# A change to a kernel

A Trainium2 kernel in raw Bass. Each change is traced through the code before it is run; then its result is given, and at the end why.

## The inputs

From the reference program:

~~~python
D_MODEL = 1024
BATCH = 1
SEQ = 1024
DEPTH = 2
DEC_BATCH = 8
DEC_SEQ = 4
PAST_LEN = 4096
PAGE_SIZE = 128
N_MIXERS = 2
N_ATTN_LAYERS = (DEPTH + 1) // 2
N_MLSTM_LAYERS = DEPTH // 2
N_META = 16
EPS = 1e-6
ATT_HEADS = 16
ATT_KV_HEADS = 4
ATT_GROUP = ATT_HEADS // ATT_KV_HEADS
ATT_HEAD_DIM = D_MODEL // ATT_HEADS
WINDOW = 128
ATT_BLOCK = 128
NUM_BUCKETS = 32
MAX_DISTANCE = 128
ML_HEADS = 4
ML_DK = (D_MODEL // 2) // ML_HEADS
ML_DV = D_MODEL // ML_HEADS
ML_CHUNK = 64
GATE_SOFTCAP = 15.0
D_FF = 4 * D_MODEL
kernel_name = "hybrid_swa_sink_mlstm_decoder_step"
~~~

The reference program's inputs, by name, type and shape:

~~~text
x_prompt: float32 [1, 1024, 1024]
x_sample: float32 [8, 4, 1024]
cache_k: float32 [1, 8, 128, 4, 64]
cache_v: float32 [1, 8, 128, 4, 64]
state_C: float32 [1, 8, 4, 128, 256]
state_n: float32 [1, 8, 4, 128]
state_m: float32 [1, 8, 4]
meta_tokens: float32 [16, 1024]
rel_table: float32 [32, 16]
norm_mix: float32 [2, 1024]
norm_mlp: float32 [2, 1024]
attn_w_qkv: float32 [1, 1024, 1536]
attn_q_norm: float32 [1, 64]
attn_k_norm: float32 [1, 64]
attn_sinks: float32 [1, 16]
attn_w_o: float32 [1, 1024, 1024]
mlstm_w_in: float32 [1, 1024, 3072]
mlstm_w_gate: float32 [1, 1024, 8]
mlstm_b_gate: float32 [1, 8]
mlstm_out_norm: float32 [1, 1024]
mlstm_w_out: float32 [1, 1024, 1024]
mlp_w_up: float32 [2, 1024, 4096]
mlp_w_down: float32 [2, 4096, 1024]
~~~

## The kernel

This version passes the check below. Parts that the changes do not touch are left out, as marked.

~~~python
from contextlib import ExitStack
import numpy as np
import concourse.bass as bass
from concourse import mybir
F32 = mybir.dt.float32
F32R = mybir.dt.float32r
ACT = mybir.ActivationFunctionType
ALU = mybir.AluOpType
AX = mybir.AxisListType.X
P = 128
D = 1024
KC = D // P
SEQ, META, NB, NS = 1024, 16, 8, 4
SAMPLE = NB * NS
BLK = 128
NBLK = SEQ // BLK
COL_S = SEQ
COL_M = SEQ + SAMPLE
T = SEQ + SAMPLE + META
TG = 358
TP = 3 * TG
TG1 = COL_M // 3
TILES = NBLK + 1
LAST = SAMPLE + META
EPS = 1e-6
QH, KH, HD, WIN = 16, 4, 64, 128
# ... lines 27 to 32 left out
BUCKETS, MAX_DISTANCE = 32, 128
LINE = 384
# ... lines 35 to 56 left out
def is_down(u):
    for u0 in (U_MLP0, U_MLP1):
        if u0 <= u < u0 + 8 * SLICES:
            return (u - u0) % 8 >= 4
    return False
def shape_constants():
# ... lines 63 to 71 left out
    js, ts = j % SAMPLE, t[:, :SAMPLE]
# ... lines 73 to 75 left out
def bucket_constant():
    out = np.zeros((BUCKETS + 1, LINE), np.float32)
    exact = BUCKETS // 2
    for e in range(LINE):
# ... lines 80 to 99 left out
def build(nc, a, out, scratch):
    with ExitStack() as ctx:
# ... lines 102 to 109 left out
        BUF = 4320
# ... lines 111 to 115 left out
        h_hi = at("h_hi", R1, [P, KC, TP], F32R)
        h_lo = at("h_lo", R2, [P, KC, TP], F32R)
# ... lines 118 to 123 left out
        hsq_hi = at("hsq_hi", R4, [P, TP], F32R)
        hsq_f = at("hsq_f", R4 + BUF, [P, TP])
        hsq_lo = at("hsq_lo", R4 + BUF, [P, TP], F32R)
# ... lines 127 to 133 left out
        v_tok = at("v_tok", R0 + 8608, [P, TILES, KH * HD])
        bias = at("bias", R0 + 8608 + 9216, [P, QH, 2 * BLK])
        v_meta = at("v_meta", R0 + 8608 + 9216 + 16384, [META, KH * HD])
# ... lines 137 to 142 left out
        sinks = at("sinks", at_c + 160, [P, QH])
        nsinks = at("nsinks", at_c + 224, [P, QH])
# ... lines 145 to 151 left out
        ps = ctx.enter_context(nc.psum_tensor("ps", [P, 8, 512], F32))
# ... lines 153 to 164 left out
        x_by_act, x_by_dve = sem("x_by_act"), sem("x_by_dve")
        raw_in = [sem("raw_in0"), sem("raw_in1")]
        w_hi_ready, w_lo_ready = sem("w_hi_ready"), sem("w_lo_ready")
        out_ready = sem("out_ready")
        out_free = sem("out_free")
# ... lines 170 to 173 left out
        head_sq, head_lo = sem("head_sq"), sem("head_lo")
        qk_sum, qk_ln, qk_rstd, qk_normed = sem("qk_sum"), sem("qk_ln"), sem("qk_rstd"), sem("qk_normed")
        vt_ready, v_taken = sem("vt_ready"), sem("v_taken")
        up_done, act_split, sq_done = sem("up_done"), sem("act_split"), sem("sq_done")
        line_out = sem("line_out")
        cache_t, cache_c, stored = sem("cache_t"), sem("cache_c"), sem("stored")
# ... lines 180 to 186 stand in the diff
            if down:
                return raw_k4[:, slot, :, 256 * j:256 * j + 256]
            return raw_k8[:, slot, :, 128 * j:128 * j + 128]
# ... lines 190 to 196 stand in the diff
                                 ACT.Copy).then_inc(w_hi_ready, 1)
        def split_lo(dve, slot, rslot, j, down, hi_wait):
            dve.wait_ge(w_hi_ready, hi_wait)
            nc.vector.tensor_tensor(unit_view(w_lo, slot, down), raw_unit(j, rslot, down),
# ... lines 201 to 208 stand in the diff
                split_lo(dve, u % 4, (u // 2) % 2, u % 2, is_down(u), u + 1)
        def out_banks(n):
            return 3 * (n % 2)
        def chunk_mms(slot, k, kc, cols, bank, hi, lo, k_of, start, stop, w=TG):
# ... lines 213 to 235 left out
        def pe_unit(pe, u, n, hi, lo, sides=None, first_norm=None, side_at=(2, 4, 6), w=TG):
            pe.wait_ge(w_lo_ready, u + 1)
            if n >= 2:
                pe.wait_ge(out_free, n - 1)
            for k in range(KC):
                if first_norm is not None:
                    pe.wait_ge(norm_lo, KC * first_norm + k + 1)
                if sides and k in side_at:
                    sides(side_at.index(k))
                last = chunk_mms(u % 4, k, 8, slice(0, P), out_banks(n), hi, lo, k, k == 0, k == KC - 1, w)
# ... lines 246 to 255 stand in the diff
        def norm_lo_dve(dve, m, f, x, h_hi, h_lo):
            dve.wait_ge(norm_hi, KC * m + f + 1)
            t = norm_cols(m)
            nc.vector.scalar_tensor_tensor(out=h_lo[:, f, t], in0=x[:, f, t], scalar=gains[:, gain_of[m], f:f + 1],
                                           in1=h_hi[:, f, t].bitcast(F32), op0=ALU.mult, op1=ALU.subtract
                                           ).then_inc(norm_lo, 1)
        def norm_acc_dve(dve, m, f):
            dve.wait_ge(norm_sq, KC * m + f + 1)
            if f >= 2:
                dve.wait_ge(norm_acc, (KC - 1) * m + f - 1)
            first = sq[0] if f == 1 else acc
            t = norm_cols(m)
            nc.vector.tensor_tensor(acc[:, t], first[:, t], sq[f % 2][:, t], ALU.add).then_inc(norm_acc, 1)
        def norm_pe(pe, m, g):
            pe.wait_ge(norm_acc, (KC - 1) * (m + 1))
            if g == 2:
                pe.wait_ge(norm_ln, 3 * m + 1)
            w = TG1 if m == 3 else TG
            nc.tensor.matmul(ps[:, 6 + g % 2, 0:w], ones, acc[:, g * w:g * w + w], start=True, stop=True
                             ).then_inc(norm_summed, 1)
# ... lines 276 to 283 left out
        def times_rstd(dst, n, scale=1.0, rows=slice(0, P), w=TG):
            r = rstd[rows, :, :] if w == TG else rstd1(rows)
            nc.vector.scalar_tensor_tensor(out=dst, in0=ps[rows, out_banks(n):out_banks(n) + 3, 0:w], scalar=scale,
                                           in1=r, op0=ALU.mult, op1=ALU.mult
                                           ).then_inc(out_free, 1)
        def x_rows(c):
            return BLK if c < NBLK else LAST
# ... lines 291 to 298 left out
        def load_x(sp):
            for c in range(TILES):
                if c < NBLK:
                    sp.dma_start(x_tok[:, c, :], a["x_prompt"][0, c * P:c * P + P, :]).then_inc(x_in[c], 16)
                else:
                    sp.dma_start(x_tok[0:SAMPLE, c, :], a["x_sample"].rearrange("b s d -> (b s) d")
                                 ).then_inc(x_in[c], 16)
                    sp.dma_start(x_tok[SAMPLE:LAST, c, :], a["meta_tokens"]).then_inc(x_in[c], 16)
        def x_tile_wait(eng, c):
            eng.wait_ge(x_in[c], 16 if c < NBLK else 32)
        def load_pe(pe):
            pe.wait_ge(ident_in, 16)
            for c in range(TILES):
                x_tile_wait(pe, c)
                n = x_rows(c)
                for half in range(2):
                    i = 2 * c + half
                    if i >= 8:
                        pe.wait_ge((x_by_act, x_by_dve)[half], (i - 8) // 2 + 1)
# ... lines 318 to 321 left out
                    last.then_inc(xt_ready, 1)
        def take_x(eng, c, half):
            n = x_rows(c)
# ... lines 325 to 331 stand in the diff
                dst = raw_k8[:, r % 2, :, :].rearrange("p k (c g d) -> p k c g d", c=2, g=2)
                for g in range(2):
                    for c in range(2):
                        c0 = gp * 512 + g * 256 + (i + c) * HD
# ... lines 336 to 342 stand in the diff
            for gp in range(2):
                for g in range(2):
                    sp.dma_start(raw_k8[HD * g:HD * g + HD, r % 2, 4 * gp:4 * gp + 4, :],
                                 w[gp, g][:, :, c0:c0 + 256]).then_inc(raw_in[r % 2], 16)
        def load_cols(sp, w, r, c0):
            sp.dma_start(raw_k8[:, r % 2, :, :],
                         w.rearrange("(k p) n -> p k n", p=P)[:, :, c0:c0 + 256]).then_inc(raw_in[r % 2], 16)
        V_UNITS, K_UNITS = 2, 2
        def qk_dst(u):
            c = u - V_UNITS
# ... lines 353 to 355 left out
        def qkv_side_pe(pe, u, g):
            s = 3 * u + g
            if s >= 2:
                t = s - 2
                pe.wait_ge(v_taken, t + 1) if t < 3 * V_UNITS else pe.wait_ge(qk_ln, t + 1 - 3 * V_UNITS)
            elif s == 0:
                pe.wait_ge(norm_ln, 3)
            if u >= V_UNITS:
                pe.wait_ge(head_lo, u - V_UNITS + 1)
                o = ps[:, side_bank(s), 0:TG]
                nc.tensor.matmul(o, head_ones_r[:, :], hsq_hi[:, g * TG:g * TG + TG], start=True, stop=False)
                nc.tensor.matmul(o, head_ones_r[:, :], hsq_lo[:, g * TG:g * TG + TG], start=False, stop=True
                                 ).then_inc(qk_sum, 1)
            else:
                pe.wait_ge(out_free, u + 1)
                src = vT[u]
                for t in range(4 * g, min(4 * g + 4, TILES)):
                    n = x_rows(t)
                    last = nc.tensor.transpose(ps[0:n, side_bank(s), (t % 4) * P:(t % 4) * P + P],
                                               src[:, t * P:t * P + n], ident)
                last.then_inc(vt_ready, 1)
        def qkv_pe(pe):
# ... lines 378 to 388 stand in the diff
                act.wait_ge(qk_sum, s + 1)
                if u > V_UNITS:
                    act.wait_ge(qk_normed, s - 2)
                nc.scalar.activation(head_rstd[:, g, :], ps[:, side_bank(3 * u + g), 0:TG], ACT.Ln,
                                     scale=1.0 / HD, bias=eps[:, 0:1]).then_inc(qk_ln, 1)
                act.wait_ge(qk_ln, s + 1)
                nc.scalar.activation(head_rstd[:, g, :], head_rstd[:, g, :], ACT.Exp, scale=-0.5
                                     ).then_inc(qk_rstd, 1)
        def qkv_act(act):
            for u in range(12):
                split_hi_static(act, u + AHEAD)
                if u == 0:
                    norm_rstd_act(act, 0)
                elif u > V_UNITS:
                    qkv_side_act(act, u - 1)
                if u == V_UNITS:
                    act.wait_ge(ident_in, 16)
                    nc.scalar.activation(head_ones_r[:, :], head_ones, ACT.Copy)
                    act.wait_ge(vt_ready, 3 * V_UNITS)
                if u >= V_UNITS:
                    act.wait_ge(out_free, u + 1)
                    if u > V_UNITS:
# ... lines 411 to 417 stand in the diff
                    gain = 1 if u < V_UNITS + K_UNITS else 0
                    dve.wait_ge(qk_rstd, 3 * (u - V_UNITS) + g + 1)
                    d = qk_dst(u)[:, g * TG:g * TG + TG]
                    nc.vector.scalar_tensor_tensor(out=d, in0=d, scalar=qk_gain[:, gain:gain + 1],
                                                   in1=head_rstd[:, g, :], op0=ALU.mult, op1=ALU.mult
                                                   ).then_inc(qk_normed, 1)
                else:
                    dve.wait_ge(vt_ready, 3 * u + g + 1)
                    if u == 0 and g == 0:
                        dve.wait_ge(x_saved, 16)
                        dve.wait_ge(norm_sq, KC)
                    n, tiles = (P, 4) if g < 2 else (LAST, 1)
                    nc.vector.tensor_copy(
# ... lines 431 to 449 stand in the diff
                for gp in range(2):
                    last = nc.tensor.transpose(ps[0:n, 4 + j, gp * P:gp * P + P], kn[:, gp, t * P:t * P + n], ident)
                last.then_inc(cache_t, 1)
        def caches_dve(dve):
            for j, (t, n) in enumerate(cache_src):
                dve.wait_ge(cache_t, j + 1)
                nc.vector.tensor_copy(tokout[j][0:n, :], ps[0:n, 4 + j, 0:256]).then_inc(cache_c, 1)
        def caches_v(sp):
# ... lines 458 to 460 left out
            sp.wait_ge(v_taken, 6)
            sp.dma_start(out[3][0, 0].rearrange("s h d -> s (h d)"), v_tok[:, NBLK - 1, :]).then_inc(kv_out, 16)
            for b in range(NB):
                sp.dma_start(out[5][0, b, WIN - NS:WIN].rearrange("s h d -> s (h d)"),
                               v_tok[NS * b:NS * b + NS, NBLK, :]).then_inc(kv_out, 16)
# ... lines 466 to 471 left out
        rel_ext = at("rel_ext", R4 + 2 * BUF, [BUCKETS + 1, QH])
        bucket = at("bucket", R4 + 2 * BUF + 64, [BUCKETS + 1, LINE])
        line = at("line", R0 + 35232, [QH, LINE])
        s_bias = at("s_bias", R1, [P, WIN + NS])
        line_in, line_mm, line_c = sem("line_in"), sem("line_mm"), sem("line_c")
        bias_in = sem("bias_in")
        rel_one = sem("rel_one")
        def bias_pool(pool):
            pool.dma_start(bucket[:, :], a["buckets"]).then_inc(line_in, 16)
            pool.dma_start(rel_ext[0:BUCKETS, :], a["rel_table"]).then_inc(line_in, 16)
        def line_src(base, dims):
            return bass.AP(scratch["line"].tensor, base, dims)
        def line_write(sp):
            sp.wait_ge(line_c, 1)
            sp.dma_start(scratch["line"][:, :, :], line[:, :].unsqueeze(1).to_broadcast([QH, BLK, LINE])
                         ).then_inc(line_out, 16)
        def bias_read(sp):
# ... lines 489 to 492 left out
            for s in range(4):
                gp, ip = divmod(s, 2)
                for par in range(2):
                    sp.dma_start(bias[:, 4 * s + 2 * par:4 * s + 2 * par + 2, :],
                                   line_src((8 * gp + 4 * par + 2 * ip) * BLK * LINE + BLK - 1,
                                            [[LINE - 1, P], [BLK * LINE, 2], [1, 2 * BLK]])
# ... lines 499 to 514 left out
        o_hi_done, o_taken, vmeta_done = sem("o_hi_done"), sem("o_taken"), sem("vmeta_done")
# ... lines 516 to 545 left out
        def att_transpose_pe(pe, n):
# ... lines 547 to 550 left out
            for k in range(4):
                bank = 4 + k // 2
                for part, (c0, nk) in enumerate(((k0, npk), (BLK, nq))):
                    if nk:
                        o = ps[0:nk, bank, (k % 2) * 2 * BLK + part * BLK:][:, 0:nq]
                        last = nc.tensor.transpose(o, prob[p_buf(n)][0:nq, k, c0:c0 + nk],
                                                   ident[0:nq, 0:nq])
            last.then_inc(t_done, 1)
        def att_values_pe(pe, n):
# ... lines 560 to 565 left out
            for i in range(2):
                for part, (t, nk) in enumerate(((pt, npk), (b - 1 if b else None, nq))):
                    for par in range(2):
                        cols = slice((2 * gp + par) * HD, (2 * gp + par) * HD + HD)
                        o = ps[HD * par:HD * par + HD, 6 + n % 2, BLK * i:BLK * i + nq]
                        v = v_tok[:, t, cols] if t is not None else v_meta[:, cols]
                        if nk:
                            last = nc.tensor.matmul(o, v, probT[0:nk, 2 * par + i, part, 0:nq],
                                                    start=part == 0 or npk == 0, stop=part == 1)
            last.then_inc(pv_done, 1)
        def att_pe(pe):
# ... lines 577 to 590 stand in the diff
                    turn_k_pe(pe, 2 * (n - NG))
                    turn_k_pe(pe, 2 * (n - NG) + 1)
                if n == NG + 2:
# ... lines 594 to 599 stand in the diff
            (qc, nq), (pc, _, npk), k0, k1, step = block_of(n)
            b3 = p_buf(n)
            st = stat[0:nq, b3, :, :]
# ... lines 603 to 605 left out
            elif n == 2:
                dve.wait_ge(qk_sum, 30)
# ... lines 608 to 664 left out
        def att_o_dve(dve, n):
# ... lines 666 to 669 left out
            nc.vector.tensor_tensor(lo, src, hi.bitcast(F32), ALU.subtract).then_inc(o_taken, 1)
        def att_act(act):
            for n in range(NG + LAG):
                if n >= LAG:
# ... lines 674 to 696 stand in the diff
                    att_o_dve(dve, n - LAG - 1)
            sample_softmax_dve(dve)
            sample_scale_dve(dve)
        SK = WIN + SAMPLE
# ... lines 701 to 704 left out
        pnT = at("pnT", R1 + 544 + 24576, [SAMPLE, 4, P])
# ... lines 706 to 711 left out
        small += [(s_sink[64 * half:64 * half + 64, 0:1],
                   bass.AP(a["attn_sinks"].tensor, 0, [[1, QH], [0, NS], [1, 1]])) for half in range(2)]
# ... lines 714 to 718 left out
        def sample_loads(sp):
# ... lines 720 to 723 left out
            for half in range(2):
                sp.dma_start(s_bias[64 * half:64 * half + 64, :],
                               line_src(BLK - 1, [[BLK * LINE, QH], [LINE - 1, NS], [1, WIN + NS]])
# ... lines 727 to 740 left out
        def turn_k_pe(pe, j):
# ... lines 742 to 744 left out
            elif j == 2:
# ... lines 746 to 771 left out
        def sample_scores_pe(pe):
# ... lines 773 to 775 left out
            for t in range(4):
                for c, ncol, keys in ((0, WIN, lambda gp, b: kcT[:, gp, b, :]),
                                      (WIN, SAMPLE, lambda gp, b: kn[:, gp, COL_S:COL_M])):
                    for gp in range(2):
                        for half in range(2):
                            b = 2 * t + half
                            c0 = 256 * (t % 2) + c
                            o = ps[64 * half:64 * half + 64, 2 + t // 2, c0:c0 + ncol]
# ... lines 784 to 811 left out
        def sample_turn_pe(pe):
# ... lines 813 to 815 left out
            for t in range(4):
                last = nc.tensor.transpose(ps[0:SAMPLE, 6, P * t:P * t + P], s_prob[:, t, WIN:SK], ident)
            last.then_inc(s_turns, 1)
        def sample_copy_dve(dve):
            dve.wait_ge(s_turns, 6)
            nc.vector.tensor_copy(pnT[:, :, :], ps[0:SAMPLE, 6, :].rearrange("p (t r) -> p t r", t=4)
# ... lines 822 to 826 left out
        def sample_values_pe(pe):
            pe.wait_ge(sp_copied, 2)
            own = pnT[:, :, :].rearrange("p t (h r) -> p t h r", h=2)
            for gp in range(2):
                cols = slice(P * gp, P * gp + P)
                nc.tensor.matmul(ps[:, 6, 256 * gp:256 * gp + 256], v_tok[0:SAMPLE, NBLK, cols],
# ... lines 833 to 849 left out
        def sample_o_dve(dve):
            for k in range(4):
                src, hi, lo = sample_o(k % 2, k // 2)
                dve.wait_ge(so_hi, 2 * (k // 2) + 2)
                nc.vector.tensor_tensor(lo, src, hi.bitcast(F32), ALU.subtract).then_inc(so_lo, 1)
        def add_x_dve(dve, n, f, x, m):
            dve.wait_ge(out_ready, n + 1)
            view, w = (grp1, TG1) if m == 3 else (grp, TG)
            nc.vector.tensor_tensor(view(x[:, f, :]), view(x[:, f, :]), ps[:, out_banks(n):out_banks(n) + 3, 0:w],
                                    ALU.add).then_inc(out_free, 1)
# ... lines 860 to 876 left out
        def wo_pe(pe):
# ... lines 878 to 889 left out
            for c in range(2, KC):
                pe_unit(pe, U_WO + c, N_WO + c, o_hi, o_lo)
        def project_act(act, u0, n0, m, x, h_hi):
            for c in range(KC):
                split_hi_static(act, u0 + c + AHEAD)
                act.wait_ge(out_free, n0 + c + 1)
                norm_act(act, m, c, x, h_hi)
        def project_dve(dve, u0, n0, m, x, h_hi, h_lo):
            for c in range(KC):
                split_lo_static(dve, u0 + c + AHEAD)
                if c >= 2:
                    norm_acc_dve(dve, m, c - 1)
                dve.wait_ge(x_back[c], 32)
                add_x_dve(dve, n0 + c, c, x, m)
            norm_acc_dve(dve, m, KC - 1)
            dve.wait_ge(out_ready, n0 + KC)
            for c in range(KC):
                norm_lo_dve(dve, m, c, x, h_hi, h_lo)
        def mlp_slice_sp(sp, layer, u0, i):
# ... lines 909 to 911 left out
            for j in range(4):
                slot = (r0 + j) % 2
                sp.wait_ge(w_lo_ready, i * 8 + (2 * (r0 + j) - 2))
                if j < 2:
                    src = up[:, :, bass.ds(i * 512 + 256 * j, 256)]
                    sp.dma_start(raw_k8[:, slot, :, :], src).then_inc(raw_in[slot], 16)
                else:
                    src = down[:, bass.ds(i * 4, 4), 512 * (j - 2):512 * (j - 2) + 512]
                    sp.dma_start(raw_k4[:, slot, :, :], src).then_inc(raw_in[slot], 16)
        def local_outs(j):
            return j + 1 if j < 4 else 2 * j - 2
        def mlp_raw_wait(u0, i, j):
            r = u0 // 2 + j // 2
            base = raw_target(u0 // 2 + (j // 2) % 2 - 2)
            return r % 2, i * 32 + (base + 16 * (j // 4 + 1))
        def mlp_split_hi(act, u0, n0, i, j):
            jj = j + AHEAD
            rslot, rwait = mlp_raw_wait(u0, i, jj)
            done = (n0 - 1, n0)[j] if j < 2 else n0 + local_outs(j - 2)
            split_hi(act, (u0 + jj) % 4, rslot, jj % 2, 4 <= jj < 8, rwait, i * 12 + done)
# ... lines 932 to 936 left out
        def mlp_slice_act(act, layer, u0, n0, i, prefetch=8, norm=None):
            ups = 4 * SLICES * layer
            t, _, _ = mlp_cols(layer)
            for j in range(8):
                if j < prefetch:
                    mlp_split_hi(act, u0, n0, i, j)
                if j < 4:
                    act.wait_ge(out_free, i * 12 + (n0 + j + 1))
                    nc.scalar.activation(act_hi[:, j, t], relu[j % 2][:, t], ACT.Square).then_inc(up_done, 1)
                elif norm:
                    for o in (2 * j - 8, 2 * j - 7):
                        act.wait_ge(out_free, i * 12 + (n0 + 5 + o))
                        if o == 0:
                            act.wait_ge(act_split, i * 4 + (ups + 4))
                        norm_act(act, norm[0], o, norm[1], norm[2])
        def mlp_slice_dve(dve, layer, u0, n0, i, x, prefetch=8, norm=None):
# ... lines 953 to 955 left out
            for j in range(8):
                if j < prefetch:
                    mlp_split_lo(dve, u0, i, j)
                if j < 4:
                    n = n0 + j
                    dve.wait_ge(out_ready, i * 12 + (n + 1))
                    nc.vector.scalar_tensor_tensor(out=view(relu[j % 2][:, :]),
                                                   in0=ps[:, out_banks(n):out_banks(n) + 3, 0:w], scalar=0.0,
                                                   in1=r, op0=ALU.max, op1=ALU.mult
                                                   ).then_inc(out_free, 1)
                    dve.wait_ge(out_free, i * 12 + (n + 1))
# ... lines 967 to 972 left out
                    nc.vector.tensor_tensor(act_lo[:, j, t], relu_sq[:, t], act_hi[:, j, t].bitcast(F32),
                                            ALU.subtract).then_inc(act_split, 1)
                else:
                    for o in (2 * j - 8, 2 * j - 7):
                        n = n0 + 4 + o
                        dve.wait_ge(out_ready, i * 12 + (n + 1))
                        dve.wait_ge(out_free, i * 12 + (n0 + o - 7))
                        nc.vector.tensor_tensor(view(x[:, o, :]), view(x[:, o, :]),
                                                ps[:, out_banks(n):out_banks(n) + 3, 0:w], ALU.add
                                                ).then_inc(out_free, 1)
                        if norm and o:
                            if o >= 2:
                                norm_acc_dve(dve, norm[0], o - 1)
                            norm_lo_dve(dve, norm[0], o - 1, *norm[1:])
            if norm:
                norm_acc_dve(dve, norm[0], KC - 1)
                norm_lo_dve(dve, norm[0], KC - 1, *norm[1:])
        def mlp_slice_pe(pe, layer, u0, n0, i, h_hi, h_lo):
            ups = 4 * SLICES * layer
            _, w, _ = mlp_cols(layer)
            for j in range(8):
                pe.wait_ge(w_lo_ready, i * 8 + (u0 + j + 1))
                slot = (u0 + j) % 4
                deep, hi, lo = (8, h_hi, h_lo) if j < 4 else (4, act_hi, act_lo)
                for c in range(1 if j < 4 else 2):
                    o = j if j < 4 else 4 + 2 * (j - 4) + c
                    pe.wait_ge(out_free, i * 12 + (n0 + o - 1))
# ... lines 1000 to 1015 left out
        u_s = at("u_s", R0 + 8 * ROWB, [MH, SAMPLE])
# ... lines 1017 to 1036 left out
        sw_s = at("sw_s", R4 + 4096, [P, SAMPLE])
# ... lines 1038 to 1042 left out
        qz = at("qz", R2 + 10240, [P, MH, NB, SAMPLE])
        y_s = at("y_s", R2 + 14336, [P, DV])
        y_gs = at("y_gs", R2 + 15360, [P, KC, SAMPLE])
# ... lines 1046 to 1056 left out
        dec_s = at("dec_s", at_c + 352 + 512, [P, SAMPLE])
        w_s = at("w_s", at_c + 352 + 640, [P, MH, SAMPLE])
# ... lines 1059 to 1092 left out
        def gates_pool(pool):
            pool.wait_ge(out_free, N_IN)
# ... lines 1095 to 1102 left out
        def gates_pe(pe):
            n = N_IN
            pe.wait_ge(wg_split, 1)
            pe.wait_ge(out_free, n - 1)
# ... lines 1107 to 1117 left out
        def gates_act1(act):
            act.wait_ge(gate_dve, 1)
            act.wait_ge(out_free, N_IN + 1)
# ... lines 1121 to 1128 left out
        def gates_dve(dve):
# ... lines 1130 to 1135 left out
            nc.vector.tensor_tensor(grp(t_f[:, :]), ps[64:64 + MH, out_banks(N_IN):out_banks(N_IN) + 3, 0:TG],
                                    rstd[64:64 + MH, :, :], ALU.mult).then_inc(out_free, 1)
# ... lines 1138 to 1197 left out
        def s_loads(sp):
# ... lines 1199 to 1204 left out
            sp.dma_start(dec_s[:, :], line_src(COL_S, [[TP, MH], [0, SAMPLE], [1, SAMPLE]])).then_inc(s_in, 16)
# ... lines 1206 to 1235 left out
        def in_side_pe(pe, vc, g):
# ... lines 1237 to 1243 left out
            pe.wait_ge(out_free, N_IN + 1 + 8 + vc + 1)
# ... lines 1245 to 1253 left out
        def s_prep_pe(pe):
            pe.wait_ge(out_free, N_IN + 1 + 8)
# ... lines 1256 to 1271 left out
        def s_prep_dve(dve):
# ... lines 1273 to 1276 left out
            nc.vector.tensor_tensor(sw_s[:, :], ps[:, 7, P:P + SAMPLE], dec_s[:, :], ALU.mult).then_inc(s_prep, 1)
# ... lines 1278 to 1287 left out
        def in_side_dve(dve, vc):
            if vc == 0:
                dve.wait_ge(gate_act, 4)
                dve.wait_ge(stored, 16 * 2)
                nc.vector.memset(v[SAMPLE:64, NBLK, :, :], 0.0).then_inc(v_ones, 1)
# ... lines 1293 to 1305 left out
        def in_act(act):
            for c in range(24):
# ... lines 1308 to 1318 left out
                if c >= 16:
                    act.wait_ge(out_free, N_IN + c + 2)
# ... lines 1321 to 1378 left out
        def hview(bank, n, rows=P):
# ... lines 1380 to 1407 left out
        def outputs_pe(pe, c):
            pe.wait_ge(qs_ready, c)
            if c == 1:
                pe.wait_ge(out_free, N_OUT)
# ... lines 1412 to 1424 left out
        def states_pe(pe, c):
            pe.wait_ge(kts_ready, c + 1)
            rows, t = (slice(SAMPLE, LAST), NBLK) if c == 0 else (slice(0, P), c - 1)
            if c == 0:
                pe.wait_ge(out_free, N_OUT - 1)
# ... lines 1430 to 1440 left out
        def chunks_pe(pe):
            keys_pe(pe, 1)
            for c in range(1, TILES):
                outputs_pe(pe, c)
                if c < NBLK:
                    scores_pe(pe, c + 1)
                states_pe(pe, c)
                if c < NBLK:
# ... lines 1449 to 1494 left out
        def keys_dve(dve, c):
# ... lines 1496 to 1499 left out
            else:
                dve.wait_ge(wk0_ready, 1)
                rows, wk = slice(SAMPLE, LAST), wk0[SAMPLE:LAST, :].unsqueeze(2)
# ... lines 1503 to 1539 left out
        def y_lo_dve(dve, c):
            cs = slice(BLK * (c - 1), BLK * c)
            dve.wait_ge(yhi_ready, c)
            nc.vector.tensor_tensor(y_lo[:, :, cs], y_g[:, :, :], y_hi[:, :, cs].bitcast(F32), ALU.subtract
                                    ).then_inc(ylo_ready, 1)
        def chunks_dve(dve):
# ... lines 1546 to 1548 left out
            for c in range(1, TILES):
                root_dve(dve, c)
                states_dve(dve, c, (0, 1))
                if c < NBLK:
# ... lines 1553 to 1557 left out
                if c < NBLK:
# ... lines 1559 to 1566 left out
        def wk0_act(act):
            act.wait_ge(cols_ready, 1)
            act.wait_ge(mlast_in, 16)
            for h in range(MH):
                last = nc.scalar.activation(wk0[SAMPLE:LAST, h:h + 1], mlast[SAMPLE:LAST, h:h + 1], ACT.Exp,
                                            bias=colv[SAMPLE:LAST, NBLK, h:h + 1])
# ... lines 1573 to 1603 left out
        def chunks_act(act):
            decay_act(act, 2)
            for c in range(1, TILES):
# ... lines 1607 to 1611 left out
                if c == NBLK:
# ... lines 1613 to 1628 left out
        def s_num_pe(pe):
            pe.wait_ge(sw_ready, NBLK)
# ... lines 1631 to 1665 left out
        def s_gate_dve(dve):
# ... lines 1667 to 1674 left out
            nc.vector.tensor_tensor(y_lo[:, :, SC], y_gs[:, :, :], y_hi[:, :, SC].bitcast(F32), ALU.subtract
# ... lines 1676 to 1717 left out
        def x2_load(sp):
            sp.wait_ge(ylo_ready, NBLK)
# ... lines 1720 to 1735 left out
        def out_pe(pe):
# ... lines 1737 to 1741 left out
            pe.wait_ge(y_ready, NBLK)
            first_out_pe(pe, 0)
            pe.wait_ge(ylo_ready, NBLK)
            pe.wait_ge(s_lo, 1)
            first_out_pe(pe, 2).then_inc(out_ready, 1)
            for c in range(1, KC):
# ... lines 1748 to 1753 left out
                pe_unit(pe, U_OUT + c, N_OUT + c, y_hi, y_lo, sides, side_at=at_k, w=TG1)
        def out_dve(dve):
            for c in range(KC):
                split_lo_static(dve, U_OUT + c + AHEAD)
# ... lines 1758 to 1762 left out
                for f in NORM3_AT[c]:
                    if f:
                        norm_acc_dve(dve, 3, f)
                dve.wait_ge(x2_in[c], 48)
                add_x_dve(dve, N_OUT + c, c, x2, 3)
            norm_acc_dve(dve, 3, KC - 1)
# ... lines 1769 to 1772 left out
        def out_act(act):
            for c in range(KC + 1):
                if c < KC:
                    split_hi_static(act, U_OUT + c + AHEAD)
                for f in NORM3_AT[c]:
                    act.wait_ge(out_free, N_OUT + f + 1)
# ... lines 1779 to 1784 left out
                    norm_act(act, 3, f, x2, h_hi2)
        y_st = at("y_st", R0, [P, TILES, D])
        y_t, y_act, y_dve, y_out = sem("y_t"), sem("y_by_act"), sem("y_by_dve"), sem("y_out")
        def y_pe(pe):
            pe.wait_ge(out_free, N_MLP1 + 12 * SLICES)
# ... lines 1790 to 1803 left out
        def y_store(sp):
            for i in range(2 * TILES):
# ... lines 1806 to 1808 left out
                if t < NBLK:
                    sp.dma_start(out[0][0, t * P:t * P + P, cols], y_st[:, t, cols]).then_inc(y_out, 16)
                else:
                    sp.dma_start(out[1].rearrange("b s d -> (b s) d")[:, cols], y_st[0:SAMPLE, t, cols]
# ... lines 1813 to 1818 left out
        @block.sync
        def _(sp):
            load_x(sp)
# ... lines 1822 to 1828 stand in the diff
                    sp.dma_start(scratch["x0"], x[:, :, :]).then_inc(x_saved, 16)
                if r == 2:
                    line_write(sp)
# ... lines 1832 to 1864 left out
            y_store(sp)
        @block.gpsimd
# ... lines 1867 to 1872 stand in the diff
                    sample_bias_pool(pool)
            gates_pool(pool)
# ... lines 1875 to 1882 left out
        def _(act):
# ... lines 1884 to 1888 left out
            for dst, src in small:
                act.dma_start(dst, src, allow_slow_non_contiguous=True).then_inc(const_in, 16)
# ... lines 1891 to 1903 stand in the diff
            sample_copy_act(act)
            sample_o_act(act)
            project_act(act, U_WO, N_WO, 1, x, h_hi)
# ... lines 1907 to 1913 left out
            mlp_slice_act(act, 0, U_MLP0, N_MLP0, SLICES - 1, norm=(2, x, h_hi))
# ... lines 1915 to 1926 left out
                nc.scalar.activation(o, src, ACT.Copy).then_inc(y_act, 1)
        @block.vector
# ... lines 1929 to 1936 stand in the diff
            dve.wait_ge(gains_t, 1)
            nc.vector.tensor_copy(gains[:, :, :].rearrange("p m k -> p (m k)"), ps[:, 7, 0:5 * KC]
                                  ).then_inc(gains_ready, 1)
# ... lines 1940 to 1951 stand in the diff
            nc.vector.tensor_scalar(qk_gain[:, 0:1], qk_gain[:, 0:1], HD ** -0.5, None, ALU.mult)
            nc.vector.tensor_scalar(bg15[:, :], bgate[:, :], 1.0 / CAP, None, ALU.mult)
# ... lines 1954 to 1957 left out
            project_dve(dve, U_WO, N_WO, 1, x, h_hi, h_lo)
# ... lines 1959 to 1961 left out
            for dst, src in wg_cols:
                last = nc.vector.tensor_tensor(wg_lo[:, :, dst], wg_raw[:, :, src], wg_hi[:, :, dst].bitcast(F32),
                                               ALU.subtract)
# ... lines 1965 to 1968 left out
            mlp_slice_dve(dve, 0, U_MLP0, N_MLP0, SLICES - 1, x, norm=(2, x, h_hi, h_lo))
# ... lines 1970 to 1977 left out
            dve.wait_ge(n_out, 32)
            for i in range(1, 2 * TILES, 2):
                o, src = y_take(dve, i)
# ... lines 1981 to 1996 stand in the diff
            for g in range(3):
                norm_pe(pe, 1, g)
            with pe.Fori(0, SLICES) as i:
                mlp_slice_pe(pe, 0, U_MLP0, N_MLP0, i, h_hi, h_lo)
# ... lines 2001 to 2004 left out
            for g in range(3):
                norm_pe(pe, 3, g)
# ... lines 2007 to 2017 left out
_SCRATCH = {"x0": [P, KC, TP], "x1": [P, KC, TP], "og": [P, KC, TP], "line": [QH, BLK, LINE]}
# ... lines 2019 to 2038 left out
~~~

## The check

Each version is built for the chip and then run in the instruction-level simulator with its race detector on. The run must end, and the outputs must be finite and agree with the reference within bounds. A version can fail by a data race, a semaphore race, a deadlock, NaN or inf, wrong values, a read of memory that it has not written, or a refusal by the build. The simulator fills memory that was never written with NaN and refuses most reads of bytes that still belong to an earlier tile. The race detector takes semaphore waits and drains, with what follows from them, as order. Queue order serves between TensorE's matmuls and transposes, except in the row-tile case below; on another engine it does not order a compute instruction's write after an earlier compute instruction's read, whatever the distance. It also counts as data races, when nothing orders them, two engines on one PSUM bank and 32-partition quadrant, reads included; two matmuls from different row tiles of one tiling mode into one bank and quadrant; and two Pool instructions in which different Q7 cores both read or both write the same 16 partitions, the cores being counted from each operand's start partition. A wait on an engine's compute instruction covers its earlier compute instructions. Most reads of SBUF or PSUM bytes last written under another tensor's name are refused, padding included.

## Change 1, to the kernel above

~~~diff
--- before.py
+++ after.py
@@ -180,7 +180,7 @@
         kv_out = sem("kv_out")
         raw_k8 = raw[:, :, :].rearrange("p s (k n) -> p s k n", k=8)
         raw_k4 = raw[:, :, :].rearrange("p s (k n) -> p s k n", k=4)
-        raw_per = [16] * 2 + [64] * 4 + [64] * 4 + [16] * 200
+        raw_per = [0, 16] + [64] * 4 + [64] * 4 + [16] * 200
         def raw_target(r):
             return sum(raw_per[r % 2:r + 1:2])
         def raw_unit(j, slot, down):
@@ -190,7 +190,8 @@
         def unit_view(w, slot, down):
             return w[:, slot, :].rearrange("p (k n) -> p k n", k=4 if down else 8)
         def split_hi(act, slot, rslot, j, down, raw_wait, outs_wait):
-            act.wait_ge(raw_in[rslot], raw_wait)
+            if raw_wait is not None:
+                act.wait_ge(raw_in[rslot], raw_wait)
             if outs_wait is not None:
                 act.wait_ge(out_ready, outs_wait)
             nc.scalar.activation(unit_view(w_hi, slot, down), raw_unit(j, rslot, down),
@@ -201,8 +202,10 @@
                                     unit_view(w_hi, slot, down).bitcast(F32), ALU.subtract
                                     ).then_inc(w_lo_ready, 1)
         def split_hi_static(act, u):
+            if u < 2:
+                act.wait_ge(line_in, 48)
             if u < U_END:
-                split_hi(act, u % 4, (u // 2) % 2, u % 2, is_down(u), raw_target(u // 2),
+                split_hi(act, u % 4, (u // 2) % 2, u % 2, is_down(u), raw_target(u // 2) if u >= 2 else None,
                          outs_through(u - 4) if u >= 4 else None)
         def split_lo_static(dve, u):
             if u < U_END:
@@ -246,10 +249,15 @@
             last.then_inc(out_ready, 1)
         def norm_cols(m):
             return slice(0, COL_M if m == 3 else TP)
-        def norm_act(act, m, f, x, h_hi):
+        def norm_hi_act(act, m, f, x, h_hi):
             t = norm_cols(m)
             nc.scalar.activation(h_hi[:, f, t], x[:, f, t], ACT.Copy,
                                  scale=gains[:, gain_of[m], f:f + 1]).then_inc(norm_hi, 1)
+        def norm_act(act, m, f, x, h_hi):
+            norm_hi_act(act, m, f, x, h_hi)
+            norm_sq_act(act, m, f, x)
+        def norm_sq_act(act, m, f, x):
+            t = norm_cols(m)
             if f >= 2:
                 act.wait_ge(norm_acc, (KC - 1) * m + f - 1)
             nc.scalar.activation(sq[f % 2][:, t], x[:, f, t], ACT.Square).then_inc(norm_sq, 1)
@@ -325,7 +333,7 @@
             eng.wait_ge(xt_ready, 2 * c + half + 1)
             src = ps[:, (2 * c + half) % 8, :].rearrange("p (f n) -> p f n", f=4)[:, :, 0:n]
             return x[:, 4 * half:4 * half + 4, c * P:c * P + n], src
-        def load_qkv(sp, r):
+        def load_qkv(sp, r, landed=None):
             w = a["attn_w_qkv"][0].rearrange("(k p) n -> p k n", p=P)
             if r >= 2:
                 gp, i = (r - 2) // 2, 2 * (r % 2)
@@ -336,7 +344,7 @@
                         sp.dma_start(dst[:, :, c, g, :], w[:, :, c0:c0 + HD]).then_inc(raw_in[r % 2], 16)
             else:
                 c0 = 256 * (5 - r)
-                sp.dma_start(raw_k8[:, r % 2, :, :], w[:, :, c0:c0 + 256]).then_inc(raw_in[r % 2], 16)
+                sp.dma_start(raw_k8[:, r % 2, :, :], w[:, :, c0:c0 + 256]).then_inc(landed or raw_in[r % 2], 16)
         def load_wo(sp, r):
             w = a["attn_w_o"][0].rearrange("(gp g i d) n -> gp g d i n", gp=2, g=2, i=4)
             c0 = 256 * (r - U_WO // 2)
@@ -378,11 +386,13 @@
             for u in range(12):
                 if u == 0:
                     pe_unit(pe, u, u, h_hi, h_lo, first_norm=0)
-                    for g in range(3):
-                        norm_pe(pe, 0, g)
+                    pe.wait_ge(line_c, 1)
+                elif u == 1:
+                    pe_unit(pe, u, u, h_hi, h_lo, lambda g: norm_pe(pe, 0, g), side_at=(5, 6, 7))
+                elif u == 2:
+                    pe_unit(pe, u, u, h_hi, h_lo, lambda i: qkv_side_pe(pe, i // 3, i % 3), side_at=(1, 2, 3, 5, 6, 7))
                 else:
-                    pe_unit(pe, u, u, h_hi, h_lo, lambda g, u=u: qkv_side_pe(pe, u - 1, g),
-                            side_at=(2, 4, 6) if u == 2 else (5, 6, 7) if u == 1 else (4, 5, 6))
+                    pe_unit(pe, u, u, h_hi, h_lo, lambda g, u=u: qkv_side_pe(pe, u - 1, g), side_at=(4, 5, 6))
         def qkv_side_act(act, u):
             for g in range(3):
                 s = 3 * (u - V_UNITS) + g
@@ -411,7 +421,6 @@
                         act.wait_ge(qk_sum, 3 * (u - V_UNITS))
                     nc.scalar.activation(hsq_f[:, :], qk_dst(u), ACT.Square)
                     nc.scalar.activation(hsq_hi[:, :], qk_dst(u), ACT.Square).then_inc(head_sq, 1)
-            qkv_side_act(act, 11)
         def qkv_side_dve(dve, u):
             for g in range(3):
                 if u >= V_UNITS:
@@ -431,19 +440,26 @@
                         v_tok[0:n, 4 * g:4 * g + tiles, u * P:(u + 1) * P],
                         ps[0:n, side_bank(3 * u + g), :].rearrange("p (t n) -> p t n", t=4)[:, 0:tiles, :]
                     ).then_inc(v_taken, 1)
+        def hsq_lo_dve(dve, u):
+            dve.wait_ge(head_sq, u - V_UNITS + 1)
+            nc.vector.tensor_tensor(hsq_lo[:, :], hsq_f[:, :], hsq_hi[:, :].bitcast(F32), ALU.subtract
+                                    ).then_inc(head_lo, 1)
         def qkv_dve(dve):
             for u in range(12):
                 split_lo_static(dve, u + AHEAD)
-                if u:
+                if u == 2:
+                    qkv_side_dve(dve, 0)
+                if u >= 2:
                     qkv_side_dve(dve, u - 1)
                 dve.wait_ge(out_ready, u + 1)
                 if u == 0:
                     dve.wait_ge(norm_rstd, 1)
                 times_rstd(grp(qk_dst(u) if u >= V_UNITS else vT[u][:, :]), u)
-                if u >= V_UNITS:
-                    dve.wait_ge(head_sq, u - V_UNITS + 1)
-                    nc.vector.tensor_tensor(hsq_lo[:, :], hsq_f[:, :], hsq_hi[:, :].bitcast(F32), ALU.subtract
-                                            ).then_inc(head_lo, 1)
+                if V_UNITS <= u < 11:
+                    hsq_lo_dve(dve, u)
+                if u == V_UNITS + 1:
+                    dve.wait_ge(v_taken, 6)
+                    nc.vector.tensor_copy(v_meta[:, :], v_tok[SAMPLE:LAST, NBLK, :]).then_inc(vmeta_done, 1)
         cache_src = [(NBLK - 1, BLK), (NBLK, SAMPLE)]
         def caches_pe(pe):
             for j, (t, n) in enumerate(cache_src):
@@ -577,14 +593,13 @@
             pe.wait_ge(vmeta_done, 1)
             pe.wait_ge(v_taken, 6)
             for n in range(NG + LAG):
-                if n == 2:
-                    for g in range(3):
-                        qkv_side_pe(pe, 11, g)
                 if n == LAG:
                     pe.wait_ge(qk_ln, 30)
                     pe.wait_ge(cache_c, 2)
                 if n >= LAG:
                     att_transpose_pe(pe, n - LAG)
+                if n < 2:
+                    pe.wait_ge(out_free, 11 + n)
                 if n == 1:
                     caches_pe(pe)
                 if NG <= n < NG + 2:
@@ -594,6 +609,9 @@
                     sample_scores_pe(pe)
                 if n < NG:
                     att_scores_pe(pe, n)
+                if n == 2:
+                    for g in range(3):
+                        qkv_side_pe(pe, 11, g)
                 if n >= LAG:
                     att_values_pe(pe, n - LAG)
         def att_softmax_dve(dve, n):
@@ -674,23 +692,25 @@
                     att_pT_act(act, n - LAG)
                 if 1 <= n <= NG:
                     att_exp_act(act, n - 1)
+                if n == 2:
+                    qkv_side_act(act, 11)
                 if NG <= n < NG + 2:
                     turn_k_act(act, 2 * (n - NG) + 1)
         def att_dve(dve):
-            dve.wait_ge(v_taken, 6)
-            nc.vector.tensor_copy(v_meta[:, :], v_tok[SAMPLE:LAST, NBLK, :]).then_inc(vmeta_done, 1)
             dve.wait_ge(bias_in, 16 * 8)
             for n in range(NG + LAG + 1):
                 if n == 2:
-                    qkv_side_dve(dve, 11)
+                    hsq_lo_dve(dve, 11)
+                    dve.wait_ge(qk_sum, 30)
+                    caches_dve(dve)
                 if n == SPREAD_AT:
                     spread_dve(dve)
                 if n < NG:
                     att_softmax_dve(dve, n)
-                if n == 2:
-                    caches_dve(dve)
                 if 1 <= n <= NG:
                     att_den_dve(dve, n - 1)
+                if n == 2:
+                    qkv_side_dve(dve, 11)
                 if NG <= n < NG + 2:
                     turn_k_dve(dve, 2 * (n - NG))
                 if n > LAG:
@@ -1822,7 +1842,8 @@
             for r in range(U_MLP0 // 2):
                 if r >= 2:
                     sp.wait_ge(w_lo_ready, 2 * r - 2)
-                load_qkv(sp, r) if r < 6 else load_wo(sp, r)
+                if r:
+                    load_qkv(sp, r) if r < 6 else load_wo(sp, r)
                 if r == 1:
                     sp.wait_ge(x_by_act, TILES)
                     sp.wait_ge(x_by_dve, TILES)
@@ -1867,6 +1888,7 @@
         def _(pool):
             nc.gpsimd.memset(rel_ext[BUCKETS:BUCKETS + 1, :], 1.0).then_inc(rel_one, 1)
             bias_pool(pool)
+            load_qkv(pool, 0, line_in)
             for n in range(NG):
                 att_scale_pool(pool, n)
                 if n == BUILD_AT:
@@ -1891,13 +1913,15 @@
             for c in range(TILES):
                 o, i = take_x(act, c, 0)
                 nc.scalar.activation(o, i, ACT.Copy).then_inc(x_by_act, 1)
+            split_hi_static(act, 0)
             act.wait_ge(x_by_act, TILES)
             act.wait_ge(x_by_dve, TILES)
             act.wait_ge(gains_ready, 1)
             for f in range(KC):
-                norm_act(act, 0, f, x, h_hi)
-                if f in (1, 2):
-                    split_hi_static(act, f - 1)
+                norm_hi_act(act, 0, f, x, h_hi)
+            split_hi_static(act, 1)
+            for f in range(KC):
+                norm_sq_act(act, 0, f, x)
             qkv_act(act)
             att_act(act)
             sample_exp_act(act)
@@ -1929,8 +1953,6 @@
         def _(dve):
             nc.vector.memset(eps[:, :], EPS)
             nc.vector.memset(x[:, :, T:TP], 0.0)
-            dve.wait_ge(line_mm, 1)
-            nc.vector.tensor_copy(line[:, :], ps[0:QH, 0, 0:LINE]).then_inc(line_c, 1)
             for c in range(TILES):
                 o, i = take_x(dve, c, 1)
                 nc.vector.tensor_copy(o, i).then_inc(x_by_dve, 1)
@@ -1940,12 +1962,14 @@
             dve.wait_ge(gains_ready, 1)
             dve.wait_ge(x_by_dve, TILES)
             dve.wait_ge(x_by_act, TILES)
+            split_lo_static(dve, 0)
             for f in range(KC):
                 norm_lo_dve(dve, 0, f, x, h_hi, h_lo)
-                if f:
-                    norm_acc_dve(dve, 0, f)
-                if f in (1, 2):
-                    split_lo_static(dve, f - 1)
+            split_lo_static(dve, 1)
+            dve.wait_ge(line_mm, 1)
+            nc.vector.tensor_copy(line[:, :], ps[0:QH, 6, 0:LINE]).then_inc(line_c, 1)
+            for f in range(1, KC):
+                norm_acc_dve(dve, 0, f)
             dve.wait_ge(const_in, 16 * len(small))
             nc.vector.tensor_scalar(nsinks[:, :], sinks[:, :], -1.0, None, ALU.mult)
             nc.vector.tensor_scalar(s_sink[:, 1:2], s_sink[:, 0:1], -1.0, None, ALU.mult)
@@ -1981,16 +2005,16 @@
                 nc.vector.tensor_copy(o, src).then_inc(y_dve, 1)
         @block.tensor
         def _(pe):
-            pe.wait_ge(line_in, 32)
-            pe.wait_ge(rel_one, 1)
-            nc.tensor.matmul(ps[0:QH, 0, 0:LINE], rel_ext[:, :], bucket[:, :], start=True, stop=True
-                             ).then_inc(line_mm, 1)
-            pe.wait_ge(line_c, 1)
             load_pe(pe)
             pe.wait_ge(gains_in, 48)
             pe.wait_ge(x_by_dve, 8)
             nc.tensor.transpose(ps[:, 7, 0:5 * KC], gain_rows[:, :], ident[0:5 * KC, 0:5 * KC]
                                 ).then_inc(gains_t, 1)
+            pe.wait_ge(line_in, 48)
+            pe.wait_ge(rel_one, 1)
+            pe.wait_ge(x_by_act, 8)
+            nc.tensor.matmul(ps[0:QH, 6, 0:LINE], rel_ext[:, :], bucket[:, :], start=True, stop=True
+                             ).then_inc(line_mm, 1)
             qkv_pe(pe)
             att_pe(pe)
             wo_pe(pe)
~~~

### Trace

1. Hunks in order.
- `raw_per` starts `[0, 16]`, which touches targets on `raw_in[0]`.
- `split_hi` and `split_hi_static`: units 0 and 1 wait `line_in` 48 instead of `raw_in`.
- `norm_act` is split into `norm_hi_act` and `norm_sq_act`.
- `load_qkv` gains `landed`.
- `qkv_pe`: the norm 0 sums move into unit 1, and the sides of units 0 and 1 both go into unit 2.
- `qkv_side_act(act, 11)` leaves `qkv_act`.
- `qkv_dve`: sides 0 and 1 come at u=2, `hsq_lo_dve` is split out, and the `v_meta` copy moves to u=3.
- `att_pe`: new waits `out_free` 11 and 12; side 11 follows scores 2.
- `att_act`: side 11 at n=2, after exp 1.
- `att_dve`: `hsq_lo_dve` 11, `qk_sum` 30, caches, softmax 2, den 1, then side 11.
- SP skips r=0; Pool loads it with `line_in`.
- ACT and DVE prologues are reordered; the line matmul goes from bank 0 to bank 6, after `load_pe`.

2. `raw_in[0]` counts. r=0 no longer increments it. `raw_target(2)` = 0+64, and the r=2 load has 2·2 DMAs of 16 = 64. r=4: 128. On `raw_in[1]`: r=1 gives 16, r=3 gives 80. The MLP base comes from `raw_target`, so it shifts with the list. Consistent.

3. Can `line_in` be met by a subset? It gets exactly three DMAs of 16 (buckets, rel_table, raw r=0), and both waits on it ask for 48, the total. The Trainium skill's DMA page warns that partial values say nothing when DMAs share a semaphore; only the full sum is used. DVE's `raw_unit` read follows `w_hi_ready`, which follows ACT's wait. SP's r=2 load into slot 0 waits `w_lo_ready` 2, so both halves have been read. Closed.

4. Prologue. ACT: takes x, hi 0, eight `norm_hi`, hi 1, then eight `norm_sq`. DVE: lo 0 (w_hi 1), eight `norm_lo`, lo 1 (w_hi 2), the line copy (`line_mm`), then `norm_acc` f=1..7. Square f≥2 waits `norm_acc` f-1 and acc f waits `norm_sq` f+1: f=1 needs squares 0 and 1, square 2 needs acc 1, square 7 needs acc 6. No cycle. `line_mm` depends on `line_in`, `rel_one`, `x_by_act` 8 and `load_pe`, none of which waits for norm work.

5. Bank 6 for the line. x transposes reach it at i=6 and i=14, both half 0, read by ACT; i=14 is tile 7, hence `x_by_act` 8. DVE reads the bank before `line_c`; PE waits `line_c` after unit 0 and before `norm_pe` writes bank 6. Unit 0 uses banks 0 to 2 and its `norm_lo` wait follows DVE's waits on both x counters at TILES, so x tile 8 in banks 0 and 1 is gone. Bank 7's gains copy precedes `norm_acc` 7 on DVE. Closed.

6. Could something overwrite `bucket` (R4+2·BUF+64 onward) before the later matmul? `acc` is written only after DVE waits `line_mm`, so it is safe wherever it lies. ACT's first `sq` writes have no such wait; the addresses of `sq` are left out, so this cannot be decided. Likewise `split_hi` 0 now precedes ACT's wait `x_by_dve` TILES, which matters only if `w_hi` shares bytes with `x_tok`; those lines are also left out.

7. Unit 1: sides at k=5,6,7 call `norm_pe` 0..2, waiting `norm_acc` 7; g=2 waits `norm_ln` 1. ACT at u=0 does hi 2 (raw_in[1] 16, no out wait), then `norm_rstd_act`. DVE at u=0 waits `norm_rstd`, but PE unit 1 needs only `w_lo_ready` 2, already given. No cycle.

8. Unit 2: six sides, s=0..5. s=0 waits `norm_ln` 3, which clears banks 6 and 7; s=2 waits `v_taken` 1, s=3 waits 2, s=5 waits 4. Side 1 waits `out_free` 2, given by DVE at u=1. DVE at u=2 does lo 4 (w_hi 5; ACT needs `out_ready` 1 and raw 64), then six takes in order. ACT's hsq write waits `vt_ready` 6, so the vT reads are done. Unit 3: s=6 waits `v_taken` 5, s=7 waits 6, s=8 waits `qk_ln` 1, given at ACT u=3 from `qk_sum` 1. Middle trip u=7: s=18 waits `qk_ln` 11, and earlier sides give 12. Fine.

9. `v_meta` at R0+34208. DVE waits `v_taken` 6 before reading `v_tok`, and the first take had waited `x_saved` 16 and `norm_sq` 8. `v_meta` spans 1024 bytes and ends at 35232, exactly where `line` starts. PE's `vmeta_done` wait is met earlier than before. Closed.

10. Entry to attention. Unit 10 is in banks 0 to 2, unit 11 in 3 to 5. `out_free` 11 precedes scores 0 and 12 precedes scores 1 and `caches_pe` (banks 4, 5). The exact banks of the scores are left out, but the samples' 2 and 3 and the transposes' 4 and 5 fit a pair per trip.

11. n=2, is there a cycle? DVE: `hsq_lo_dve(11)` waits `head_sq` 10, given by ACT at u=11; then `qk_sum` 30. PE: scores 2, then side 11: s=33 waits `qk_ln` 26, s=34 27, s=35 28. `qk_ln` 27 comes from side 10. ACT: exp 1, needing softmax 1 from DVE's n=1, then side 11 on `qk_sum` 28 with `qk_normed` 25..27, all given. So `qk_ln` 28 arrives, `qk_sum` 30 follows, and DVE goes on. Scores 2 would hang on DVE work of trip 2 behind its `qk_sum` 30 wait, or on ACT's side 11; its natural wait is softmax 0, though those lines are left out.

12. Is LAG 2, so that `qk_ln` 30 is awaited before side 11? With LAG=2 the former code would have waited `cache_c` 2 before scores 2, while DVE took softmax 2 before the caches: a hang. So LAG exceeds 2, and PE's wait comes on a later trip.

13. Buffers in n=2. hsq stays live across softmax 0 and 1 as before, since PE formerly read it at n=2 as well. Caches and softmax 2 both follow `qk_sum` 30, after the last hsq read. New: softmax 2 and `tokout` are written before side 11's last `head_rstd` read. Whether `prob` buffer 2 or `tokout` shares bytes with `head_rstd` is in left-out lines; nothing printed shows it. `caches_dve` waits `cache_t`, given on PE trip 1.

14. Weighing. All semaphore counts and PSUM banks that can be traced close. The riskiest printed access is the line matmul into bank 6, closed by `pe.wait_ge(x_by_act, 8)` before it and `pe.wait_ge(line_c, 1)` after unit 0. What stays open is aliasing of `sq` with `bucket`, of `w_hi` with `x_tok` and of `head_rstd` with what trip 2 writes, any of which could be a race. The forecast is a pass.

Verdict before the run: it passes the check (chance of passing: 73 in 100).

### Result

The version passed the check. It also gave the right result on a Trainium2 chip.

## Why change 1 passed

A near version failed with a data race:

~~~text
PsumBankConflict: PSUM bank conflict (core 0): DVE READ(ps) and the earlier PE WRITE(ps) both use PSUM bank 3, partitions 0-31, and nothing orders them: the earlier instruction is PE instruction #1028 and engine DVE is only synchronized with PE instructions through #1013.
Prior Instruction I-5377 :  PE Matmult out=[dt.float32@ps_set+1904:[[4096, 128], [1, 16]]] in=[dt.float32@kn_70_set+138528:[[2148, 64], [1, 16]], dt.float32@q_69_set+550962:[[8592, 64], [1, 128]]] start_tensor_calc=True stop_tensor_calc=True tile_size=(64, 128) tile_position=(64, 0) 
[cut]
~~~

From that version to this one:

~~~diff
--- before.py
+++ after.py
@@ -599,4 +599,6 @@
                 if n >= LAG:
                     att_transpose_pe(pe, n - LAG)
+                if n < 2:
+                    pe.wait_ge(out_free, 11 + n)
                 if n == 1:
                     caches_pe(pe)
@@ -700,4 +702,5 @@
                 if n == 2:
                     hsq_lo_dve(dve, 11)
+                    dve.wait_ge(qk_sum, 30)
                     caches_dve(dve)
                 if n == SPREAD_AT:
~~~

The weakest point is the entry to attention. Before change 1, `att_pe` waited `vmeta_done` 1, and DVE gave it at the top of `att_dve`, after the last `times_rstd` of `qkv_dve`. The change moves that increment to u=3, so the wait no longer covers DVE's PSUM reads of units 10 and 11 (banks 0 to 2 and 3 to 5 by `out_banks`).

`pe.wait_ge(out_free, 11 + n)` restores the order: 11 means unit 10 is read, 12 means unit 11 is read.

The near version lacks that line. Its message names a PE write of a score matmul (`kn` by `q`, 16 columns: the meta keys) at ps+1904, which is bank 3, element 368, and a DVE read of bank 3. DVE was synchronized with PE only through #1013, the write being #1028. The DVE instruction is not named; likely it is `times_rstd` of unit 11, and likely the write belongs to trip 1. Two engines on one bank and quadrant with no order is the rule, from the check and the PSUM page of the Trainium skill.

The other differing line, `dve.wait_ge(qk_sum, 30)`, keeps `caches_dve` behind side 11's sums, as the wait printed under `elif n == 2` did when the caches followed softmax 2. Its removal alone: not run.

The trace in hindsight. Step 10 decided it: unit 11 in banks 3 to 5, with `out_free` 12 before scores 1. Step 9 saw `vmeta_done` "met earlier than before" but did not note that this wait had also covered the last `times_rstd`. Step 14 ranked the line matmul in bank 6 as riskiest, whereas the near version broke in bank 3.

Steps 6, 10, 11 and 13 rested on left-out lines: the addresses of `sq`, `w_hi` and `head_rstd`, the score banks, and the natural wait of scores 2. The pass settles for the simulator that none of these open doubts is a race or a hang; the near message confirms that scores reach bank 3. The right result on the chip was a separate run.

To carry over. When a semaphore's increment is moved earlier on its engine, list everything the old wait also covered, PSUM reads of the last outputs included, and check that each is still covered by some wait.
